# A change to a kernel

A Trainium2 kernel in Tile. Each change is traced through the code before it is run; then its result is given, and at the end why.

## The inputs

From the reference program:

~~~python
D_MODEL = 1024
BATCH = 1
SEQ = 2048
DEPTH = 1
CHUNK = 64
MIX_WIDTH = D_MODEL
LRU_WIDTH = MIX_WIDTH // 2
ATT_WIDTH = MIX_WIDTH - LRU_WIDTH
LRU_BLOCKS = 8
LRU_BLOCK_W = LRU_WIDTH // LRU_BLOCKS
CONV_W = 4
LRU_C = 8.0
ATT_HEADS = 8
ATT_HEAD_DIM = ATT_WIDTH // ATT_HEADS
Q_BLOCK = 128
D_FF = -(-8 * D_MODEL // (3 * 256)) * 256
IN_COLS = 2 * LRU_WIDTH + 3 * ATT_WIDTH
EPS = 1e-6
kernel_name = "hymba_rglru_stickbreaking_block"
_drawn_inputs = setup_inputs
def setup_inputs(seed: int = 0) -> dict:
    key = jax.random.key(seed)
    ks = jax.random.split(key, 20)
    f32 = jnp.float32
    nrm = lambda k, shp, sc: jax.random.normal(k, shp, f32) * sc
    gain = lambda k, shp: 1.0 + 0.05 * jax.random.normal(k, shp, f32)
    x = jax.random.normal(ks[0], (BATCH, SEQ, D_MODEL), f32)
    u = jax.random.uniform(ks[9], (DEPTH, LRU_WIDTH), f32, 0.9, 0.999)
    a0 = u ** (1.0 / LRU_C)
    lru_lambda = jnp.log(a0) - jnp.log1p(-a0)
    return {
        "x": x,
        "norm_mix": gain(ks[1], (DEPTH, D_MODEL)),
        "w_in": nrm(ks[2], (DEPTH, D_MODEL, IN_COLS), D_MODEL ** -0.5),
        "conv_w": nrm(ks[3], (DEPTH, CONV_W, LRU_WIDTH), CONV_W ** -0.5),
        "conv_b": nrm(ks[4], (DEPTH, LRU_WIDTH), 0.01),
        "w_rg": nrm(ks[5], (DEPTH, LRU_BLOCKS, LRU_BLOCK_W, LRU_BLOCK_W), LRU_BLOCK_W ** -0.5),
        "b_rg": nrm(ks[6], (DEPTH, LRU_BLOCKS, LRU_BLOCK_W), 0.01),
        "w_ig": nrm(ks[7], (DEPTH, LRU_BLOCKS, LRU_BLOCK_W, LRU_BLOCK_W), LRU_BLOCK_W ** -0.5),
        "b_ig": nrm(ks[8], (DEPTH, LRU_BLOCKS, LRU_BLOCK_W), 0.01),
        "lru_lambda": lru_lambda,
        "norm_lru_out": gain(ks[10], (DEPTH, LRU_WIDTH)),
        "norm_att_out": gain(ks[11], (DEPTH, ATT_WIDTH)),
        "w_out": nrm(ks[12], (DEPTH, MIX_WIDTH, D_MODEL), MIX_WIDTH ** -0.5),
        "norm_ffn": gain(ks[13], (DEPTH, D_MODEL)),
        "w_ffn_in": nrm(ks[14], (DEPTH, D_MODEL, 2 * D_FF), D_MODEL ** -0.5),
        "w_ffn_out": nrm(ks[15], (DEPTH, D_FF, D_MODEL), D_FF ** -0.5),
        "norm_final": gain(ks[16], (D_MODEL,)),
    }
def setup_inputs(seed=0):
    import zlib
    import numpy as np
    out = dict(_drawn_inputs(seed))
    spreads = {}
    factors = {'b_rg': 38.786, 'b_ig': 32.523}
    for name, (base, spread) in spreads.items():
        noise = np.random.default_rng([zlib.crc32(name.encode()), seed]).standard_normal(out[name].shape)
        drawn = base * np.exp(spread * noise) if base else spread * noise
        out[name] = __import__('jax').numpy.asarray(drawn.astype(out[name].dtype))
    for name, factor in factors.items():
        out[name] = (out[name] * factor).astype(out[name].dtype)
    return out
~~~

## The kernel

This version passes the check below. Parts that the changes do not touch are left out, as marked.

~~~python
import math
from contextlib import ExitStack
import concourse.bass as bass
import concourse.tile as tile
from concourse import mybir
from concourse._compat import with_exitstack
from concourse.masks import make_identity
F32 = mybir.dt.float32
F32R = mybir.dt.float32r
I32 = mybir.dt.int32
AF = mybir.ActivationFunctionType
ALU = mybir.AluOpType
PSUM = bass.MemoryType.PSUM
DRAM = bass.MemoryType.DRAM
P = 128
S = 2048
D = 1024
KD = D // P
LRU = 512
NCT = LRU // P
H = 8
DH = 64
DFF = 2816
NF = DFF // P
GT = 512
HT = 1024
NG = S // GT
TPG = GT // P
NHALF = S // HT
TPH = HT // P
EPS = 1e-6
CONV = 4
WC = 256
SCALE = 1.0 / math.sqrt(DH)
GELU_C = 2.0 * math.sqrt(2.0 / math.pi)
LAGS = (0, 1, 2, 4)
LAGW = 2
BE = 5
UB = 4
AB = 2
WB = 4
# ... lines 42 to 48 stand in the diff
SAVE0 = 2
WAIT = 4
LESS = 4
SUMS = 2
ORDER = (("a11", "b11"), ("s3", "t3"), ("s2", "t2"), ("s1", "t1"), ("a22", "t4"), ("s4", "b22"), ("a12", "b21"))
EARLY = ("b11", "t1", "t2", "t3", "t4")
DOWN = (
    (((0, 0, 1),), ((1, 0, 1), (1, 1, -1))),
    (((1, 0, 1), (0, 0, -1)), ((0, 0, 1), (1, 0, 1))),
    (((0, 1, 1), (1, 1, -1)), ((0, 1, 1), (1, 1, 1))),
    (((1, 1, 1),), ((0, 0, -1), (0, 1, 1))),
    (((0, 0, 1), (1, 1, 1)), ((0, 0, 1), (1, 1, 1))),
    (((0, 0, 1), (0, 1, 1)), ((1, 1, 1),)),
    (((1, 0, 1), (1, 1, 1)), ((0, 0, 1),)),
)
SUMS_A = (((1, 0), (1, 1), 1), ((1, 1), None, 0), ((0, 0), None, 0), ((0, 0), (0, 1), 1), ((0, 0), (1, 1), 1),
          ((1, 0), (0, 0), -1), ((0, 1), (1, 1), -1))
CH = 2
def f32(ap):
    return ap.bitcast(F32)
@with_exitstack
def tile_block(ctx: ExitStack, tc: tile.TileContext, x, w_in, w_out, w_gu, w_dn,
               g_mix, g_ffn, g_y, g_fin, lru_p, w_gate, out):
    nc = tc.nc
    const = ctx.enter_context(tc.tile_pool(name="const", bufs=1))
    dram = ctx.enter_context(tc.tile_pool(name="dram", bufs=1, space=DRAM))
# ... lines 75 to 85 left out
    x2_d = [dram.tile([GT, D], F32, name=f"x2_d{i}") for i in range(NG)]
    h2_d = [[dram.tile([P, GT], F32, name=f"h2_d{i}_{k}") for k in range(KD)] for i in range(NG)]
    t_d = {q: [h2_d[2 + int(q[2]) - 1][k + KD // 2 * (int(q[1]) - 1)] if q[0] == "b" else
               dram.tile([P, GT], F32, name=f"{q}_d{k}") for k in range(KD // 2)] for _, q in ORDER}
    NPAIR = NF // 2
    NCH = -(-NPAIR // CH)
    act_d = [[[dram.tile([P, min(CH, NPAIR - c * CH), GT], F32, name=f"act_d{i}_{p}_{c}") for c in range(NCH)]
              for p in range(len(DOWN))] for i in range(NHALF)]
    smp = ctx.enter_context(tc.tile_pool(name="smp", bufs=2))
    def rsqrt_mean(ss, n, width, name):
        v = smp.tile([P, n], F32, tag=f"v{n}", name=f"{name}_v")
        nc.vector.tensor_scalar(out=v, in0=ss, scalar1=1.0 / width, scalar2=EPS, op0=ALU.mult, op1=ALU.add)
        t = smp.tile([P, n], I32, tag=f"t{n}", name=f"{name}_t")
        nc.vector.tensor_single_scalar(t, v.bitcast(I32), 1, op=ALU.arith_shift_right)
        y = smp.tile([P, n], F32, tag=f"y{n}", name=f"{name}_y", bufs=3)
        nc.vector.tensor_scalar(out=y.bitcast(I32), in0=t, scalar1=-1.0, scalar2=float(0x5F3759DF),
                                op0=ALU.mult, op1=ALU.add)
        nc.vector.tensor_scalar(out=v, in0=v, scalar1=-0.5, scalar2=None, op0=ALU.mult)
        for it in range(3):
            a = smp.tile([P, n], F32, tag=f"a{n}", name=f"{name}_a{it}")
            nc.vector.tensor_tensor(out=a, in0=y, in1=y, op=ALU.mult)
            b = smp.tile([P, n], F32, tag=f"b{n}", name=f"{name}_b{it}")
            nc.vector.tensor_tensor(out=b, in0=a, in1=v, op=ALU.mult)
            y2 = smp.tile([P, n], F32, tag=f"y{n}", name=f"{name}_y{it}", bufs=3)
            nc.vector.scalar_tensor_tensor(out=y2, in0=b, scalar=1.5, in1=y, op0=ALU.add, op1=ALU.mult)
# ... lines 111 to 117 left out
    def mm3(ps, w_hi, w_lo, m_hi, m_lo, first, last, more=False):
        nc.tensor.matmul(ps, lhsT=w_hi, rhs=m_hi, start=first, stop=False, skip_group_check=more)
        nc.tensor.matmul(ps, lhsT=w_hi, rhs=m_lo, start=False, stop=False, skip_group_check=more)
        nc.tensor.matmul(ps, lhsT=w_lo, rhs=m_hi, start=False, stop=last, skip_group_check=more)
    base = ExitStack()
    xp = base.enter_context(tc.tile_pool(name="xp", bufs=4, side="left"))
    htp = base.enter_context(tc.tile_pool(name="htp", bufs=KD, side="left"))
    wp = base.enter_context(tc.tile_pool(name="wp", bufs=WB, side="left"))
    stg = base.enter_context(tc.tile_pool(name="stg", bufs=4, side="left"))
    ps_d = base.enter_context(tc.tile_pool(name="ps_d", bufs=3, space=PSUM, side="left"))
    mix = ExitStack()
    lrp = mix.enter_context(tc.tile_pool(name="lrp", bufs=1, side="right"))
    atp = mix.enter_context(tc.tile_pool(name="atp", bufs=2, side="right"))
    kvp = mix.enter_context(tc.tile_pool(name="kvp", bufs=6, side="right"))
    ps_z = mix.enter_context(tc.tile_pool(name="ps_z", bufs=2, space=PSUM, side="right"))
    ps_t = mix.enter_context(tc.tile_pool(name="ps_t", bufs=2, space=PSUM, side="right"))
    ps_y = mix.enter_context(tc.tile_pool(name="ps_y", bufs=1, space=PSUM, side="right"))
# ... lines 135 to 137 left out
    def load_x(g, parts=1):
        ss = smp.tile([P, TPG, 2], F32, tag="ssx", name=f"ssx{g}")
        xs = []
        for t in range(TPG):
            xt = xp.tile([P, D], F32, tag="xt", name=f"xt{g}_{t}")
            nc.sync.dma_start(out=xt, in_=x[g * GT + t * P:g * GT + (t + 1) * P, :])
            xs.append(xt)
        yield xs
        n = TPG // parts
        for t, xt in enumerate(xs):
            for i in range(2):
                sq = stg.tile([P, GT], F32, tag="s", name=f"sq{g}_{t}_{i}")
                nc.scalar.activation(sq, xt[:, i * 512:(i + 1) * 512], AF.Square, accum_out=ss[:, t, i:i + 1])
                yield xs
            if (t + 1) % n:
                continue
            t0 = t + 1 - n
            s2 = smp.tile([P, n], F32, tag=f"ssy{n}", name=f"ssy{g}_{t}")
            nc.vector.tensor_tensor(out=s2, in0=ss[:, t0:t + 1, 0], in1=ss[:, t0:t + 1, 1], op=ALU.add)
            rs = rsqrt_mean(s2, n, D, f"rx{g}_{t}")
# ... lines 158 to 161 left out
    def make_ht(g, xs):
        hts[g] = []
        for k in range(KD):
            hi = htp.tile([P, GT], F32R, tag="ht_hi", name=f"ht_hi{g}_{k}")
            lo = htp.tile([P, GT], F32R, tag="ht_lo", name=f"ht_lo{g}_{k}")
            hts[g].append((hi, lo))
# ... lines 168 to 171 left out
            nc.vector.scalar_tensor_tensor(out=lo, in0=tp, scalar=gm[:, k:k + 1], in1=f32(hi),
# ... lines 173 to 175 left out
    def load_half(src, name, key, keep):
        hi = wp.tile([P, KD // 2, WC], F32R, tag="w_hi", name=f"{name}_hi")
        lo = wp.tile([P, KD // 2, WC], F32R, tag="w_lo", name=f"{name}_lo")
        if key in kept:
            save(0)
            for t, d in zip((hi, lo), kept[key]):
                nc.sync.dma_start(out=f32(t), in_=d)
            return hi, lo
        raw = wp.tile([P, KD // 2, WC], F32, tag="w_raw", name=f"{name}_raw", bufs=2)
        nc.sync.dma_start(out=raw, in_=src)
        nc.scalar.copy(hi, raw)
        for i in range(KD // 2):
            q = slice(i, i + 1)
            nc.gpsimd.tensor_tensor(out=lo[:, q], in0=raw[:, q], in1=f32(hi[:, q]), op=ALU.subtract)
        if keep:
            kept[key] = [dram.tile([P, KD // 2, WC], F32, name=f"{name}_d{i}") for i in range(2)]
            unsaved.append((hi, lo, *kept[key]))
        save(LATE)
        return hi, lo
    def save(late):
        while len(unsaved) > late:
            hi, lo, hi_d, lo_d = unsaved.pop(0)
            nc.sync.dma_start(out=hi_d, in_=f32(hi))
            nc.sync.dma_start(out=lo_d, in_=f32(lo))
# ... lines 200 to 202 left out
    for g in range(NG):
        for n, (kind, i) in enumerate(GROUPS):
            for j in range(2):
                cg, ks = FIRST[kind] + i, slice(j * KD // 2, (j + 1) * KD // 2)
                queue.append((w_in[cg][:, ks], f"w{g}_{cg}_{j}", (cg, j),
                              g == 0 if n % SAVE0 == 0 else g == 1))
    for g in range(NG):
        for br in range(2):
            for n in range(D // WC):
                queue.append((w_out[n][:, br * KD // 2:(br + 1) * KD // 2], f"wo{g}_{br}_{n}", ("out", br, n), g < NG - 1))
    loaded, taken = [], []
    def next_half():
        taken.append(1)
        while len(loaded) < min(len(taken) + AHEAD, len(queue)):
            loaded.append(load_half(*queue[len(loaded)]))
        return loaded[len(taken) - 1]
    def next_group():
        parts = [next_half(), next_half()]
        return lambda k, cs: (parts[k // (KD // 2)][0][:, k % (KD // 2), cs],
                              parts[k // (KD // 2)][1][:, k % (KD // 2), cs])
    def proj_col(g, cg, c, w, use, mid=None):
        ps = ps_d.tile([P, GT], F32, tag="d", name=f"pj{g}_{cg}_{c}")
        for k in range(KD):
            mm3(ps, *w(k, slice(c * P, (c + 1) * P)), *hts[g][k], k == 0, k == KD - 1)
            if k < KD - 1:
                yield
        use(cg * (WC // P) + c, ps)
# ... lines 230 to 232 left out
    def proj_t(g, cg, use, mid=None):
        w = next_group()
        for c in range(WC // P):
            yield from proj_col(g, cg, c, w, use, mid)
    def keep_qk(g):
        def use(ct, ps):
            hi = stg.tile([P, GT], F32, tag="s", name=f"sh{g}_{ct}")
            lo = stg.tile([P, GT], F32, tag="s", name=f"sl{g}_{ct}")
            nc.scalar.copy(hi.bitcast(F32R), ps)
            nc.vector.tensor_tensor(out=lo, in0=ps, in1=hi, op=ALU.subtract)
# ... lines 243 to 245 left out
            for j, t in ((0, hi), (1, lo)):
                for a in range(2):
                    nc.sync.dma_start(out=dst[2 * hp + a, j], in_=t[a * DH:(a + 1) * DH, :])
        return use
    def proj_v(g, i, mid):
        w = next_group()
        h0 = i * WC // DH
        for t in range(TPG):
            ts = slice(t * P, (t + 1) * P)
            ps = ps_d.tile([P, GT], F32, tag="d", name=f"pv{g}_{i}_{t}")
            for k in range(KD):
                hi, lo = hts[g][k]
                mm3(ps[:, :WC], hi[:, ts], lo[:, ts], *w(k, slice(0, WC)), k == 0, k == KD - 1)
                if k % 2 and k < KD - 1:
                    yield
                if k == KD // 2 and t % 2:
                    yield from mid()
            vt = stg.tile([P, WC // DH, 2, DH], F32, tag="s", name=f"vt{g}_{i}_{t}")
            pv = ps[:, :WC].rearrange("p (h d) -> p h d", d=DH)
# ... lines 265 to 282 left out
    class Pair:
        def __init__(self, g, h, jj, c, kv, prev):
# ... lines 285 to 290 left out
            self.split = None
    def score(p, s):
        qd, kss, _ = p.kv()
        n = p.n[s]
        be = p.be[s] = atp.tile([P, GT], F32, tag="be", name=f"be{p.nm}_{s}", bufs=BE)
        qs = slice((2 * p.jj + s) * P, (2 * p.jj + s + 1) * P)
# ... lines 297 to 308 left out
    def scan(p, s):
        n = p.n[s]
        ur = p.u[s][:, :n + 1][:, ::-1]
        nc.vector.tensor_tensor_scan(out=ur, data0=ur, data1=zero.broadcast_to([P, n + 1]),
                                     initial=1.0 if p.prev is None else p.prev.u[s][:, 0:1],
                                     op0=ALU.mult, op1=ALU.add)
# ... lines 315 to 317 left out
    def turn(p, s):
        nb = p.n[s] // P
        if s == 0:
            ahi = atp.tile([P, TPG, 2, P], F32R, tag="ahi", name=f"ah{p.nm}", bufs=AB)
            alo = atp.tile([P, TPG, 2, P], F32R, tag="alo", name=f"al{p.nm}", bufs=AB)
            p.split = ahi, alo
            if p.n[0] < p.n[1]:
                for t in p.split:
                    nc.gpsimd.memset(f32(t[:, nb, 0, :]), 0.0)
        ahi, alo = p.split
# ... lines 328 to 330 left out
        nc.scalar.copy(ahi[:, :nb, s, :], tp[:, :nb, :])
        nc.vector.tensor_tensor(out=alo[:, :nb, s, :], in0=tp[:, :nb, :], in1=f32(ahi[:, :nb, s, :]),
                                op=ALU.subtract)
    def weigh(p):
        ahi, alo = p.split
        vs = p.kv()[2][p.c]
        nb = p.n[1] // P
        if p.prev is None:
            p.y.append(ps_y.tile([P, 2 * P], F32, tag="y", name=f"y{p.nm}"))
        y = p.y[0]
        for b in range(nb):
            first, last = p.prev is None and b == 0, p.c == 0 and b == nb - 1
            for m, t in enumerate((ahi, alo)):
                nc.tensor.matmul(y, lhsT=vs[:, b, :], rhs=t[:, b].rearrange("p s q -> p (s q)"),
                                 start=first and m == 0, stop=last and m == 1)
# ... lines 346 to 373 left out
    def attention(g):
        first = starts[g] - (LAGS[3] if g == 0 else 0)
        last = starts[g + 1] + (LAGW if g == NG - 1 else 0)
# ... lines 377 to 390 left out
    def drive(steps, fill, n_fill):
        steps = list(steps)
        total = sum(w for w, _ in steps)
        done = at = 0
# ... lines 395 to 401 left out
        for _ in fill:
            pass
    class Lru:
# ... lines 405 to 413 left out
        def conv(self, ct, ps):
# ... lines 415 to 417 left out
            nc.scalar.copy(xpad[:, CONV - 1:CONV - 1 + GT], ps)
# ... lines 419 to 421 left out
            for i in range(1, CONV):
                nc.vector.scalar_tensor_tensor(out=xc, in0=xpad[:, i:i + GT], scalar=lp[:, ct, i:i + 1],
                                               in1=xc, op0=ALU.mult, op1=ALU.add)
# ... lines 425 to 428 left out
            self.late.append((ct, xc, xh, xl))
        def gates(self):
            if not self.late:
                return
            ct, xc, xh, xl = self.late.pop(0)
            e = ct - self.cts[0]
            r, ig = self.r[:, e, :], self.ig[:, e, :]
            for gi, dst in ((0, r), (1, ig)):
                ps = ps_d.tile([P, GT], F32, tag="d", name=f"pg{self.g}_{ct}_{gi}")
                mm3(ps, wg_hi[:, ct, gi, :], wg_lo[:, ct, gi, :], xh, xl, True, True)
                nc.scalar.activation(dst, ps, AF.Sigmoid, bias=lp[:, ct, 5 + gi:6 + gi])
# ... lines 440 to 443 left out
        def recur(self):
# ... lines 445 to 452 left out
            for e in range(len(self.cts)):
                nc.vector.scalar_tensor_tensor(out=ig[:, e, :], in0=r[:, e, :], scalar=1.0, in1=ig[:, e, :],
                                               op0=ALU.add, op1=ALU.mult)
            yield
            for e, ct in enumerate(self.cts):
                nc.vector.tensor_tensor(out=ig[:, e, :], in0=ig[:, e, :], in1=th[:, e, :], op=ALU.mult)
                nc.vector.tensor_tensor_scan(out=ig[:, e, :], data0=r[:, e, :], data1=ig[:, e, :],
                                             initial=hlast[:, ct:ct + 1], op0=ALU.mult, op1=ALU.add)
                nc.vector.tensor_copy(hlast[:, ct:ct + 1], ig[:, e, GT - 1:GT])
                yield
        def piece(self):
            if next(self.todo, self) is not self:
                yield
        def gate(self, ct, ps):
# ... lines 467 to 469 left out
            nc.scalar.copy(gx, ps)
            g2 = stg.tile([P, GT], F32, tag="acc", name=f"g2{nm}", bufs=1)
            nc.scalar.activation(g2, gx, AF.Square, scale=math.sqrt(0.044715))
            nc.vector.scalar_tensor_tensor(out=g2, in0=g2, scalar=1.0, in1=gx, op0=ALU.add, op1=ALU.mult)
# ... lines 474 to 477 left out
    def prep(g):
        rec = xs = None
        rows = iter(())
        def gate_mid():
            nonlocal xs
            for _ in range(4):
                xs = next(rows, xs)
            yield
        for kind, i in GROUPS[:-1]:
# ... lines 487 to 495 left out
            elif kind == "v":
                yield from proj_v(g, i, rec.piece)
            elif kind in "kq":
# ... lines 499 to 503 left out
            if (kind, i) == ("q", 0) and g + 1 < NG:
                rows = load_x(g + 1)
                xs = next(rows)
            if (kind, i) == ("g", 1):
                for xs in rows:
                    pass
                if g == NG - 1:
                    first.append(Mix(0, 0))
                    early = [lrp.tile([P, NCT // 2, GT], F32, tag=t, name=f"y_{t}") for t in ("r", "th")]
                    for c in range(NCT):
                        first.append(early[c // 2][:, c % 2])
                        nc.sync.dma_start(out=first[-1], in_=ylru_d[0][c])
                        first[0].take(c, split=False, yt=first[-1], keep=True)
# ... lines 517 to 524 left out
        turns = make_ht(g + 1, xs) if xs else iter(())
        for k, _ in enumerate(proj_col(g, cg, WC // P - 1, w, keep_qk(g))):
            yield
            if k and xs:
                next(turns, None)
                yield
        for _ in turns:
            yield
    class Mix:
        def __init__(self, g, br):
            self.g, self.br, self.nm = g, br, f"{g}_{br}"
            self.split = []
            self.acc = stg.tile([P, GT], F32, tag="acc", name=f"acc{self.nm}", bufs=1)
        def take(self, c, sums=True, split=True, yt=None, keep=False):
            g, nm, k = self.g, f"{self.nm}_{c}_{int(split)}", self.br * NCT + c
# ... lines 540 to 542 left out
            if split:
                hi = htp.tile([P, GT], F32R, tag="ht_hi", name=f"yhi{nm}")
                lo = htp.tile([P, GT], F32R, tag="ht_lo", name=f"ylo{nm}")
                nc.scalar.activation(hi, yt, AF.Copy, scale=gy[:, k:k + 1])
                nc.vector.scalar_tensor_tensor(out=lo, in0=yt, scalar=gy[:, k:k + 1], in1=f32(hi),
                                               op0=ALU.mult, op1=ALU.subtract)
                self.split.append((hi, lo))
            if sums and c == 0:
                nc.scalar.activation(self.acc, yt, AF.Square)
            elif sums:
                sq = stg.tile([P, GT], F32, tag="s", name=f"ysq{nm}") if keep else yt
                nc.scalar.activation(sq, yt, AF.Square)
                nc.gpsimd.tensor_tensor(out=self.acc, in0=self.acc, in1=sq, op=ALU.add)
        def sums(self):
            pss = ps_d.tile([P, GT], F32, tag="d", name=f"pss{self.nm}")
            for t in range(TPG):
                nc.tensor.matmul(pss[:, t:t + 1], lhsT=self.acc[:, t * P:(t + 1) * P], rhs=ones,
                                 start=True, stop=True)
            ss = smp.tile([P, TPG], F32, tag="ssy", name=f"ssm{self.nm}")
            nc.vector.tensor_copy(ss, pss[:, :TPG])
            self.rs = rsqrt_mean(ss, TPG, LRU, f"ry{self.nm}")
        def run(self, x2, following=None, ready=NCT):
            for n in range(D // GT):
                halves = [next_half(), next_half()]
                ns = slice(n * GT, (n + 1) * GT)
                for t in range(TPG):
                    ts = slice(t * P, (t + 1) * P)
                    po = ps_d.tile([P, GT], F32, tag="d", name=f"po{self.nm}_{n}_{t}")
                    for i, (hi, lo) in enumerate(halves):
                        for c in range(NCT):
                            yh, yl = self.split[c]
                            mm3(po[:, i * WC:(i + 1) * WC], yh[:, ts], yl[:, ts], hi[:, c], lo[:, c],
# ... lines 575 to 577 left out
                    nc.vector.scalar_tensor_tensor(out=x2[t][:, ns], in0=po, scalar=self.rs[:, t:t + 1],
                                                   in1=x2[t][:, ns], op0=ALU.mult, op1=ALU.add)
                    yield
                    if following and (n, t) == (0, TPG // 2 - 1):
                        for c in range(ready):
                            following.take(c)
                    if following and ready == NCT and (n, t) == (1, SUMS):
                        following.sums()
    def load_rows(g):
        x2 = []
        for t in range(TPG):
            xt = xp.tile([P, D], F32, tag="xt", name=f"xo{g}_{t}")
            nc.sync.dma_start(out=xt, in_=x[g * GT + t * P:g * GT + (t + 1) * P, :])
            x2.append(xt)
        return x2
    def store_rows(g, x2):
        ss = smp.tile([P, TPG, 2], F32, tag="ssx", name=f"ssf{g}")
        for t in range(TPG):
            nc.sync.dma_start(out=x2_d[g][t * P:(t + 1) * P, :], in_=x2[t])
            for i in range(2):
                sq = stg.tile([P, GT], F32, tag="s", name=f"sqf{g}_{t}_{i}")
                nc.scalar.activation(sq, x2[t][:, i * 512:(i + 1) * 512], AF.Square, accum_out=ss[:, t, i:i + 1])
        s2 = smp.tile([P, TPG], F32, tag="ssy", name=f"ssg{g}")
        nc.vector.tensor_tensor(out=s2, in0=ss[:, :, 0], in1=ss[:, :, 1], op=ALU.add)
        nc.vector.tensor_copy(rsf[:, g * TPG:(g + 1) * TPG], rsqrt_mean(s2, TPG, D, f"rf{g}"))
    def turn_rows(g, x2):
# ... lines 604 to 609 left out
        for _ in range(REST):
            yield
        for k in range(KD):
# ... lines 613 to 620 left out
    def mix_out(first, *ys):
        jobs = [(g, br) for g in range(NG) for br in range(2)]
# ... lines 623 to 625 left out
        for _ in range(WAIT):
            yield
        x2 = None
        for i, (g, br) in enumerate(jobs[:-1]):
            following = Mix(*jobs[i + 1])
            if br == 0:
                x2 = load_rows(g)
            yield from cur.run(x2, following, NCT if i + 2 < len(jobs) else NCT - 1)
# ... lines 634 to 639 left out
    with tc.manual_schedule(engines={mybir.EngineType.PE}):
        for xs in load_x(0, 2):
            pass
        gm = const.tile([P, KD], F32, name="gm")
        nc.sync.dma_start(out=gm, in_=g_mix)
        gf = const.tile([P, KD], F32, name="gf")
        nc.sync.dma_start(out=gf, in_=g_ffn)
        gy = const.tile([P, KD], F32, name="gy")
# ... lines 648 to 657 left out
        nc.vector.tensor_scalar(out=dn, in0=ey, scalar1=2.0, scalar2=None, op0=ALU.add)
        rc = const.tile([P, NCT], F32, name="rc")
        nc.vector.reciprocal(out=rc, in_=dn)
        s1 = const.tile([P, NCT], F32, name="s1")
        nc.vector.tensor_tensor(out=s1, in0=ey, in1=rc, op=ALU.mult)
        s2 = const.tile([P, NCT], F32, name="s2")
        nc.vector.tensor_tensor(out=s2, in0=s1, in1=s1, op=ALU.mult)
        pol = const.tile([P, NCT], F32, name="pol")
        nc.vector.tensor_scalar(out=pol, in0=s2, scalar1=2.0 / 17, scalar2=2.0 / 15, op0=ALU.mult, op1=ALU.add)
        for n in (13, 11, 9, 7, 5, 3, 1):
# ... lines 668 to 670 left out
            nc.vector.tensor_scalar(out=pol, in0=pt, scalar1=2.0 / n, scalar2=None, op0=ALU.add)
        l1p = const.tile([P, NCT], F32, name="l1p")
        nc.vector.tensor_tensor(out=l1p, in0=pol, in1=s1, op=ALU.mult)
# ... lines 674 to 676 left out
        nc.vector.tensor_tensor(out=sp, in0=ml, in1=l1p, op=ALU.add)
# ... lines 678 to 680 left out
        for _ in make_ht(0, xs):
            pass
# ... lines 683 to 686 left out
        n_out = 2 * TPG * (D // WC)
        drive(attention(NG - 1), mix_out(*first), n_out * (2 * NG - 1) + WAIT + 2 * (KD + REST))
# ... lines 689 to 692 left out
        prp = up_r.enter_context(tc.tile_pool(name="prp", bufs=6, side="right"))
        hca = up_r.enter_context(tc.tile_pool(name="hca", bufs=1, side="right"))
        pools = {}
        tok = {}
        def prep_tokens(half, which):
            for q in which:
                pool = hca if q in EARLY else pools["hcb"]
                tok[q] = [pool.tile([P, KD // 2, GT], F32R, tag=f"{q}_{i}", name=f"{q}_{half}_{i}") for i in range(2)]
            def split(q, kk, src, pool):
                hi, lo = (t[:, kk] for t in tok[q])
                nc.scalar.copy(hi, src)
                (nc.gpsimd if pool else nc.vector).tensor_tensor(out=lo, in0=src, in1=f32(hi), op=ALU.subtract)
            for kk in range(KD // 2):
                def load(j, i):
                    t = prp.tile([P, GT], F32, tag="r", name=f"b{j}{i}_{half}_{kk}_{len(which)}")
                    nc.sync.dma_start(out=t, in_=h2_d[2 * half + i][j * KD // 2 + kk])
                    return t
                if "b11" in which:
                    b11, b12, b22 = load(0, 0), load(0, 1), load(1, 1)
                    split("b11", kk, b11, True)
                    t3 = prp.tile([P, GT], F32, tag="r", name=f"t3_{half}_{kk}")
                    nc.vector.tensor_tensor(out=t3, in0=b22, in1=b12, op=ALU.subtract)
# ... lines 715 to 729 stand in the diff
                    split("b22", kk, load(1, 1), True)
                    split("b21", kk, load(1, 0), False)
                yield
        steps = prep_tokens(0, EARLY)
        tail.sums()
        for i, _ in enumerate(tail.run(tail_x2)):
            if i % 3 == 2:
                next(steps, None)
        store_rows(NG - 1, tail_x2)
        for _ in steps:
            pass
    base.close()
    with tc.manual_schedule(engines={mybir.EngineType.PE}), up_r, ExitStack() as uctx:
        pools["hcb"] = uctx.enter_context(tc.tile_pool(name="hcb", bufs=1, side="left"))
        wrp = uctx.enter_context(tc.tile_pool(name="wrp", bufs=2, side="left"))
        wsp = uctx.enter_context(tc.tile_pool(name="wsp", bufs=WSB, side="left"))
# ... lines 746 to 788 stand in the diff
            def keep(bank, q):
                t = tmp.tile([P, GT], F32, tag="t", name=f"{q}{nm}")
                nc.scalar.copy(t, ps[bank])
                return t
            tks = tok.copy()
            product("a", 0)
            p1 = keep("a", "p1")
            done(0)
            product("c", 1)
            done(1)
            product("a", 2, True)
            u2 = keep("a", "u2")
            u3 = tmp.tile([P, GT], F32, tag="t", name=f"u3{nm}")
            nc.vector.tensor_tensor(out=u3, in0=ps["c"], in1=u2, op=ALU.add)
            done(2)
            product("d", 3)
            use(1, 1, ps["d"], u3)
            done(3)
            product("c", 4, True)
            use(1, 0, ps["c"], u2)
            done(4)
            product("d", 5, True)
            use(0, 1, ps["d"], u2)
            done(5)
            product("b", 6)
            use(0, 0, ps["b"], p1)
            done(6)
        def turn_late(g):
            for c in range(2):
                hn = []
                for t in range(TPG):
# ... lines 820 to 823 left out
                    hn.append(ht)
                yield
                for kc in range(TPG):
                    k = c * TPG + kc
                    tp = ps_u.tile([P, GT], F32, tag="b", name=f"h2t{g}_{k}")
# ... lines 829 to 834 left out
        def turns_late():
            for g in range(2, NG):
                yield from turn_late(g)
            for kk in range(K2):
                def load(j, i):
                    t = prp.tile([P, GT], F32, tag="r", name=f"b{j}{i}_1_{kk}")
                    nc.sync.dma_start(out=t, in_=h2_d[2 + i][j * K2 + kk])
                    return t
                def store(q, t, x, y):
                    nc.gpsimd.tensor_tensor(out=t, in0=x, in1=y, op=ALU.subtract)
                    nc.sync.dma_start(out=t_d[q][kk], in_=t)
                b11, b12, b22, b21 = load(0, 0), load(0, 1), load(1, 1), load(1, 0)
                t3 = prp.tile([P, GT], F32, tag="r", name=f"t3_1_{kk}")
                store("t3", t3, b22, b12)
                store("t1", b12, b12, b11)
                store("t2", b22, b22, b12)
                store("t4", b21, b21, b22)
                yield
        def split_tokens(q):
            tok[q] = [(hca if q in EARLY else pools["hcb"]).tile([P, K2, GT], F32R, tag=f"{q}_{i}", name=f"{q}_1_{i}")
                      for i in range(2)]
            for kk in range(K2):
                t = prp.tile([P, GT], F32, tag="r", name=f"{q}_1_{kk}")
                nc.sync.dma_start(out=t, in_=t_d[q][kk])
                hi, lo = (x[:, kk] for x in tok[q])
# ... lines 860 to 881 stand in the diff
                if j == 0:
                    nc.scalar.activation(c, c, AF.Silu)
                    gates[i, k] = c
                    return
                nc.vector.tensor_tensor(out=c, in0=c, in1=gates[i, k], op=ALU.mult)
                blocks[k, i] = c
                for p, (x, y, sign) in enumerate(SUMS_A):
                    if (p in stored) or x not in blocks or (y and y not in blocks):
                        continue
                    stored.add(p)
                    e = blocks[x]
                    if y:
                        e = tmp.tile([P, GT], F32, tag="e", name=f"e{half}_{fp}_{p}", bufs=EB)
# ... lines 895 to 904 stand in the diff
        gfin = x2p.tile([P, D], F32, name="gfin")
        nc.sync.dma_start(out=gfin, in_=g_fin.broadcast_to([P, D]))
        x2s = {}
        def rows(half):
# ... lines 909 to 937 stand in the diff
                eng.tensor_tensor(out=lo, in0=src, in1=f32(hi), op=ALU.subtract)
                out.append((hi, lo))
            return out
        def add(half, p, t, ps):
            x2 = rows(half)
            for i, k, sign in DOWN[p][1]:
                xs = x2[i * TPG + t][:, k * GT:(k + 1) * GT]
                if sign > 0:
                    nc.vector.tensor_tensor(out=xs, in0=ps, in1=xs, op=ALU.add)
                else:
                    nc.vector.tensor_tensor(out=xs, in0=xs, in1=ps, op=ALU.subtract)
        def finish(half, t0, n, ss, os, parts):
            x2 = rows(half)
            for t in range(t0, t0 + n):
                for c in parts:
                    cs = slice(c * GT, (c + 1) * GT)
# ... lines 954 to 960 stand in the diff
            s2 = smp.tile([P, n], F32, tag=f"ssp{n}", name=f"ssp{half}_{t0}")
            nc.vector.tensor_tensor(out=s2, in0=ss[:, t0:t0 + n, 0], in1=ss[:, t0:t0 + n, 1], op=ALU.add)
            rs = rsqrt_mean(s2, n, D, f"ro{half}_{t0}")
            for t in range(t0, t0 + n):
# ... lines 965 to 971 stand in the diff
                        nc.scalar.activation(os[t, c], os[t, c], AF.Copy, scale=r)
# ... lines 973 to 1012 stand in the diff
    def chan(v):
        return np.asarray(v).reshape(-1, P).T
    def cols(w, n):
        k, m = w.shape
        return w.reshape(k // P, P, m // n, n).transpose(2, 1, 0, 3)
    w_gu = np.stack([cols(w_ffn_in[0][:, :DFF], P), cols(w_ffn_in[0][:, DFF:], P)], axis=1)
    lru_p = np.stack([chan(conv_w[0, i]) for i in range(CONV)]
                     + [chan(conv_b[0]), chan(b_rg[0]), chan(b_ig[0]), chan(lru_lambda[0])], axis=2)
    w_gate = np.zeros((P, NCT, 2, P), w_rg.dtype)
    b = LRU // w_rg.shape[1]
    for ct in range(NCT):
        for gi, w in enumerate((w_rg, w_ig)):
            for a in range(P // b):
                w_gate[a * b:(a + 1) * b, ct, gi, a * b:(a + 1) * b] = w[0, ct * (P // b) + a]
    return {
        "x": x[0],
        "w_in": cols(w_in[0], WC),
        "w_out": cols(w_out[0], WC),
        "w_gu": w_gu,
        "w_dn": w_ffn_out[0],
# ... lines 1033 to 1035 left out
        "g_fin": norm_final.reshape(1, D),
# ... lines 1037 to 1039 left out
def kernel(**inputs):
# ... lines 1041 to 1045 left out
    for name, a in _lay_out(**{k: np.asarray(v) for k, v in inputs.items()}).items():
        a = np.ascontiguousarray(a)
        arrays[f"in_{name}"] = a
        args.append(nc.dram_tensor(f"in_{name}", a.shape, mybir.dt.from_np(a.dtype), kind="ExternalInput").ap())
    out = nc.dram_tensor("out_0", (S, D), F32, kind="ExternalOutput").ap()
# ... lines 1051 to 1053 left out
    return r.results[0]["out_0"].reshape(1, S, D)
~~~

## The check

Each version is built for the chip and then run in the instruction-level simulator with its race detector on. The run must end, and the outputs must be finite and agree with the reference within bounds. A version can fail by a data race, a semaphore race, a deadlock, NaN or inf, wrong values, a read of memory that it has not written, or a refusal by the build. The simulator fills memory that was never written with NaN and refuses most reads of bytes that still belong to an earlier tile. Tile gives a tile its slot at its first write; tiles of one tag take their slots in the order in which the code first writes them, while other ready work may be reordered; a deadlock over slots is found when the kernel is built. The race detector takes semaphore waits and drains, with what follows from them, as order. Queue order serves between TensorE's matmuls and transposes, except in the row-tile case below; on another engine it does not order a compute instruction's write after an earlier compute instruction's read, whatever the distance. It also counts as data races, when nothing orders them, two engines on one PSUM bank and 32-partition quadrant, reads included; two matmuls from different row tiles of one tiling mode into one bank and quadrant; and two Pool instructions in which different Q7 cores both read or both write the same 16 partitions, the cores being counted from each operand's start partition. A wait on an engine's compute instruction covers its earlier compute instructions. Most reads of SBUF or PSUM bytes last written under another tensor's name are refused, padding included.

## Change 1, to the kernel above

~~~diff
--- before.py
+++ after.py
@@ -42,7 +42,7 @@
 WSB = 6
 CB = 8
 EB = 2
-OB = 8
+OB = 12
 REST = 8
 AHEAD = 2
 LATE = 2
@@ -715,15 +715,11 @@
                     split("t3", kk, t3, True)
                     yield
                     nc.vector.tensor_tensor(out=b12, in0=b12, in1=b11, op=ALU.subtract)
-                    if "b22" in which:
-                        split("b22", kk, b22, True)
                     nc.vector.tensor_tensor(out=b22, in0=b22, in1=b12, op=ALU.subtract)
                     split("t2", kk, b22, False)
                     yield
                     split("t1", kk, b12, False)
                     b21 = load(1, 0)
-                    if "b21" in which:
-                        split("b21", kk, b21, True)
                     nc.vector.tensor_tensor(out=b21, in0=b21, in1=b22, op=ALU.subtract)
                     split("t4", kk, b21, False)
                 else:
@@ -746,43 +742,57 @@
         tmp = uctx.enter_context(tc.tile_pool(name="tmp", bufs=3, side="left"))
         ps_u = uctx.enter_context(tc.tile_pool(name="ps_u", bufs=2, space=PSUM, side="left"))
         K2 = KD // 2
-        def prep_weights(nm, fp, j):
-            r = []
-            for i in range(2):
-                t = wrp.tile([P, KD, P], F32, tag="raw", name=f"r{nm}_{i}")
-                nc.sync.dma_start(out=t, in_=w_gu[2 * fp + i, j])
-                r.append(t)
+        jobs = [(half, fp, j) for half in range(NHALF) for fp in range(NF // 2) for j in range(2)]
+        raws = {}
+        def load_weights(n):
+            if n < len(jobs):
+                raws[n] = []
+                for i in range(2):
+                    t = wrp.tile([P, KD, P], F32, tag="raw", name=f"r{n}_{i}")
+                    nc.sync.dma_start(out=t, in_=w_gu[2 * jobs[n][1] + i, jobs[n][2]])
+                    raws[n].append(t)
+        def prep_weights(n, w):
+            if n not in raws:
+                return
+            r = raws.pop(n)
             a11, a12, a21, a22 = r[0][:, :K2], r[0][:, K2:], r[1][:, :K2], r[1][:, K2:]
-            w = {}
             def split(q, src, pool):
-                hi = wsp.tile([P, K2, P], F32R, tag="hi", name=f"{q}h{nm}")
-                lo = wsp.tile([P, K2, P], F32R, tag="lo", name=f"{q}l{nm}")
+                hi = wsp.tile([P, K2, P], F32R, tag="hi", name=f"{q}h{n}")
+                lo = wsp.tile([P, K2, P], F32R, tag="lo", name=f"{q}l{n}")
                 nc.scalar.copy(hi, src)
                 (nc.gpsimd if pool else nc.vector).tensor_tensor(out=lo, in0=src, in1=f32(hi), op=ALU.subtract)
                 w[q] = hi, lo
             def new(q, x, y, op):
-                t = wrp.tile([P, K2, P], F32, tag="s", name=f"{q}s{nm}", bufs=3)
+                t = wrp.tile([P, K2, P], F32, tag="s", name=f"{q}s{n}", bufs=3)
                 nc.vector.tensor_tensor(out=t, in0=x, in1=y, op=op)
                 return t
-            hi = wsp.tile([P, KD, P], F32R, tag="hi2", name=f"a1h{nm}", bufs=2)
-            lo = wsp.tile([P, KD, P], F32R, tag="lo2", name=f"a1l{nm}", bufs=2)
+            hi = wsp.tile([P, KD, P], F32R, tag="hi2", name=f"a1h{n}", bufs=2)
+            lo = wsp.tile([P, KD, P], F32R, tag="lo2", name=f"a1l{n}", bufs=2)
             nc.scalar.copy(hi, r[0])
             nc.gpsimd.tensor_tensor(out=lo, in0=r[0], in1=f32(hi), op=ALU.subtract)
             w["a11"], w["a12"] = (hi[:, :K2], lo[:, :K2]), (hi[:, K2:], lo[:, K2:])
+            yield
             s3 = new("s3", a11, a21, ALU.subtract)
+            s1 = new("s1", a21, a22, ALU.add)
             split("s3", s3, True)
-            s1 = new("s1", a21, a22, ALU.add)
+            yield
             s2 = new("s2", s1, a11, ALU.subtract)
             split("s2", s2, False)
+            yield
             split("s1", s1, False)
+            yield
             split("a22", a22, True)
             nc.vector.tensor_tensor(out=s2, in0=a12, in1=s2, op=ALU.subtract)
+            yield
             split("s4", s2, True)
-            return w
+            load_weights(n + 1)
+            yield
         def quad(nm, w, use, done=None):
-            ps = {q: ps_u.tile([P, GT], F32, tag=q, name=f"ps{q}{nm}") for q in "abcd"}
+            ps = {}
             def product(bank, n, more=False):
                 wq, tq = ORDER[n]
+                if not more:
+                    ps[bank] = ps_u.tile([P, GT], F32, tag=bank, name=f"ps{bank}{nm}")
                 for k in range(K2):
                     mm3(ps[bank], w[wq][0][:, k], w[wq][1][:, k], tks[tq][0][:, k], tks[tq][1][:, k],
                         not more and k == 0, not more and k == K2 - 1, more)
@@ -860,22 +870,25 @@
                 nc.scalar.copy(hi, t)
                 (nc.gpsimd if kk == 1 else nc.vector).tensor_tensor(out=lo, in0=t, in1=f32(hi), op=ALU.subtract)
         turns = turns_late()
-        jobs = [(half, fp, j) for half in range(NHALF) for fp in range(NF // 2) for j in range(2)]
         gates = {}
-        def job_name(half, fp, j):
-            return f"{half}_{fp}_{j}"
         late = tuple(t for _, t in ORDER if t not in EARLY)
-        ahead = prep_weights(job_name(*jobs[0]), *jobs[0][1:])
+        load_weights(0)
+        ahead = {}
+        for _ in prep_weights(0, ahead):
+            pass
         for _ in prep_tokens(0, late):
             pass
         for n, (half, fp, j) in enumerate(jobs):
-            w = ahead
+            w, ahead = ahead, {}
             blocks, stored = {}, set()
-            if n:
-                next(turns, None)
-                next(turns, None)
-            if n + 1 < len(jobs):
-                ahead = prep_weights(job_name(*jobs[n + 1]), *jobs[n + 1][1:])
+            parts = prep_weights(n + 1, ahead)
+            swap = n + 1 < len(jobs) and jobs[n + 1][0] != half
+            def done(i):
+                next(parts, None)
+                if i in (1, 4) and n:
+                    next(turns, None)
+                if swap:
+                    split_tokens(ORDER[i][1])
             def use(i, k, ps, part):
                 c = tmp.tile([P, GT], F32, tag="c", name=f"c{half}_{fp}_{j}_{i}{k}", bufs=CB)
                 nc.vector.tensor_tensor(out=c, in0=ps, in1=part, op=ALU.add)
@@ -895,10 +908,9 @@
                         nc.gpsimd.tensor_tensor(out=e, in0=blocks[x], in1=blocks[y],
                                                 op=ALU.add if sign > 0 else ALU.subtract)
                     nc.sync.dma_start(out=act_d[half][p][fp // CH][:, fp % CH], in_=e)
-            swap = n + 1 < len(jobs) and jobs[n + 1][0] != half
-            quad(job_name(half, fp, j), w, use, (lambda i: split_tokens(ORDER[i][1])) if swap else (lambda i: None))
+            quad(f"{half}_{fp}_{j}", w, use, done)
     with tc.manual_schedule(engines={mybir.EngineType.PE}), ExitStack() as dctx:
-        bp = dctx.enter_context(tc.tile_pool(name="bp", bufs=3, side="left"))
+        bp = dctx.enter_context(tc.tile_pool(name="bp", bufs=2, side="left"))
         x2p = dctx.enter_context(tc.tile_pool(name="x2p", bufs=1, side="left"))
         op = dctx.enter_context(tc.tile_pool(name="op", bufs=OB, side="left"))
         ps_w = dctx.enter_context(tc.tile_pool(name="ps_w", bufs=8, space=PSUM, side="left"))
@@ -909,29 +921,32 @@
             if half not in x2s:
                 x2s[half] = []
                 for t in range(TPH):
-                    xt = x2p.tile([P, D], F32, tag=f"x2_{t}", name=f"x2_{half}_{t}")
+                    xt = x2p.tile([P, D], F32, tag=f"x2_{half}_{t}", name=f"x2_{half}_{t}")
                     gt = half * TPH + t
                     nc.sync.dma_start(out=xt, in_=x2_d[gt // TPG][gt % TPG * P:(gt % TPG + 1) * P, :])
                     x2s[half].append(xt)
             return x2s[half]
-        def operands(half, p, c):
+        def operands(p, c):
             m = min(CH, NPAIR - c * CH)
-            nm = f"{half}_{p}_{c}"
+            nm = f"{p}_{c}"
             ta = DOWN[p][0]
-            sa = bp.tile([P, m, GT], F32, tag="act", name=f"act{nm}")
-            nc.sync.dma_start(out=sa, in_=act_d[half][p][c])
             bb = []
             for j, k, _ in ta:
-                t = bp.tile([P, m, GT], F32, tag="raw", name=f"dr{nm}_{j}{k}", bufs=6)
+                t = bp.tile([P, m, GT], F32, tag="raw", name=f"dr{nm}_{j}{k}", bufs=4)
                 r0 = c * CH * 2 * P
                 src = w_dn[r0:r0 + 2 * m * P, k * GT:(k + 1) * GT].rearrange("(m j p) c -> j p m c", j=2, p=P)
                 nc.sync.dma_start(out=t, in_=src[j])
                 bb.append(t)
+            aa = []
+            for half in range(NHALF):
+                sa = bp.tile([P, m, GT], F32, tag="act", name=f"act{half}_{nm}", bufs=3)
+                nc.sync.dma_start(out=sa, in_=act_d[half][p][c])
+                aa.append(sa)
             sb = bb[0]
             if len(ta) == 2:
                 nc.vector.tensor_tensor(out=sb, in0=bb[0], in1=bb[1], op=ALU.add if ta[1][2] > 0 else ALU.subtract)
             out = []
-            for q, src, eng in (("a", sa, nc.gpsimd), ("b", sb, nc.vector)):
+            for q, src, eng in (("b", sb, nc.vector), ("a0", aa[0], nc.gpsimd), ("a1", aa[1], nc.gpsimd)):
                 hi = bp.tile([P, m, GT], F32R, tag=f"{q}hi", name=f"{q}hi{nm}")
                 lo = bp.tile([P, m, GT], F32R, tag=f"{q}lo", name=f"{q}lo{nm}")
                 nc.scalar.copy(hi, src)
@@ -954,7 +969,7 @@
                     sq = op.tile([P, GT], F32, tag="sq", name=f"sqo{half}_{t}_{c}", bufs=1)
                     nc.scalar.activation(sq, x2[t][:, cs], AF.Square, accum_out=ss[:, t, c:c + 1])
                     o = os[t, c] = op.tile([P, GT], F32, tag="o", name=f"o{half}_{t}_{c}")
-                    if (t, c) != (TPG - 1, 0):
+                    if (half, t, c) != (NHALF - 1, TPG - 1, 0):
                         nc.gpsimd.tensor_tensor(out=o, in0=x2[t][:, cs], in1=gfin[:, cs], op=ALU.mult)
         def write(half, t0, n, ss, os):
             x2 = rows(half)
@@ -965,7 +980,7 @@
                 for c in range(2):
                     cs = slice(c * GT, (c + 1) * GT)
                     r = rs[:, t - t0:t - t0 + 1]
-                    if (t, c) == (TPG - 1, 0):
+                    if (half, t, c) == (NHALF - 1, TPG - 1, 0):
                         nc.vector.scalar_tensor_tensor(out=os[t, c], in0=x2[t][:, cs], scalar=r, in1=gfin[:, cs],
                                                        op0=ALU.mult, op1=ALU.mult)
                     elif c == 1:
@@ -973,40 +988,44 @@
                     else:
                         nc.vector.tensor_scalar(out=os[t, c], in0=os[t, c], scalar1=r, scalar2=None, op0=ALU.mult)
                     nc.sync.dma_start(out=out[half * HT + t * P:half * HT + (t + 1) * P, cs], in_=os[t, c])
-        work = [(half, p, c) for half in range(NHALF) for p in range(len(DOWN)) for c in range(NCH)]
-        ready = [operands(*w) for w in work[:2]]
+        work = [(p, c) for p in range(len(DOWN)) for c in range(NCH)]
+        ready = [operands(*w) for w in work[:1]]
         pss = {}
-        for n, (half, p, c) in enumerate(work):
-            (ahi, alo), (bhi, blo) = ready.pop(0)
-            if n + 2 < len(work):
-                ready.append(operands(*work[n + 2]))
-            if c == 0:
+        ss = [smp.tile([P, TPH, 2], F32, tag=f"sso{half}", name=f"sso{half}", bufs=1) for half in range(NHALF)]
+        os = [{} for _ in range(NHALF)]
+        for n, (p, c) in enumerate(work):
+            (bhi, blo), *a = ready.pop(0)
+            if n + 1 < len(work):
+                ready.append(operands(*work[n + 1]))
+            last = c == NCH - 1
+            for half in range(NHALF):
+                ahi, alo = a[half]
                 rows(half)
-                if p == 0:
-                    ss = smp.tile([P, TPH, 2], F32, tag="sso", name=f"sso{half}", bufs=1)
-                    os = {}
-            last = c == NCH - 1
-            for t in range(TPG):
-                if c == 0:
-                    pss[t] = ps_w.tile([P, GT], F32, tag="w", name=f"pw{half}_{p}_{t}")
-                ts = slice(t * P, (t + 1) * P)
-                m = min(CH, NPAIR - c * CH)
-                for i in range(m):
-                    mm3(pss[t], ahi[:, i, ts], alo[:, i, ts], bhi[:, i], blo[:, i],
-                        c == 0 and i == 0, last and i == m - 1)
-                if not last:
-                    continue
-                add(half, p, t, pss[t])
-                if p == len(DOWN) - 1:
-                    finish(half, t, 1, ss, os, (0,))
-                    if t >= TPG - 2:
-                        write(half, *((0, TPG - 1) if t == TPG - 2 else (t, 1)), ss, os)
-            if last and p == len(DOWN) - 2:
+                for t in range(TPG):
+                    if c == 0:
+                        pss[half, t] = ps_w.tile([P, GT], F32, tag="w", name=f"pw{half}_{p}_{t}")
+                    ps = pss[half, t]
+                    ts = slice(t * P, (t + 1) * P)
+                    m = min(CH, NPAIR - c * CH)
+                    for i in range(m):
+                        mm3(ps, ahi[:, i, ts], alo[:, i, ts], bhi[:, i], blo[:, i],
+                            c == 0 and i == 0, last and i == m - 1)
+                    if not last:
+                        continue
+                    add(half, p, t, ps)
+                    if p == len(DOWN) - 1:
+                        finish(half, t, 1, ss[half], os[half], (0,))
+                        if half == 0 and t == TPG - 1:
+                            write(half, 0, TPG, ss[half], os[half])
+                        elif half and t >= TPG - 2:
+                            write(half, *((0, TPG - 1) if t == TPG - 2 else (t, 1)), ss[half], os[half])
+            if p == len(DOWN) - 1 and c < NHALF:
                 for t in range(TPG, TPH):
-                    finish(half, t, 1, ss, os, (0, 1))
+                    finish(c, t, 1, ss[c], os[c], (0, 1))
                     if t % 2:
-                        write(half, t - 1, 2, ss, os)
-                finish(half, 0, TPG, ss, os, (1,))
+                        write(c, t - 1, 2, ss[c], os[c])
+            if p == len(DOWN) - 1 and NHALF <= c < 2 * NHALF:
+                finish(c - NHALF, 0, TPG, ss[c - NHALF], os[c - NHALF], (1,))
 def _lay_out(x, norm_mix, w_in, conv_w, conv_b, w_rg, b_rg, w_ig, b_ig, lru_lambda, norm_lru_out, norm_att_out,
              w_out, norm_ffn, w_ffn_in, w_ffn_out, norm_final):
     import numpy as np
~~~

### Trace

1. Hunks in order.
- `OB` 8 to 12: tag "o".
- `prep_tokens`: two inner branches removed.
- `prep_weights` becomes a generator; `load_weights` takes over tag "raw" (bufs 2); s1 is formed earlier (tag "s", bufs 3); tags hi/lo (6), hi2/lo2 (2).
- `quad`: PSUM tiles created inside `product`; two tiles of tag "a" and two of "d" per quad.
- Job loop: `done` drives weight preparation, `turns` and `split_tokens`.
- `bp` bufs 3 to 2; `x2p` tags per half.
- `operands`: both halves per call, raw bufs 4, act bufs 3, tags b/a0/a1.
- `finish`/`write`: special case for half 1 only.
- Down loop: work is (p, c), 8 accumulators, `ss` per half, finish calls moved.

2. Removed branches. They sit under `"b11" in which`, so `which` is EARLY, which holds neither "b22" nor "b21". They never ran, so no wait goes with them.

3. Generator count. `prep_weights` has six yields and `quad` calls `done` seven times. done(0) does hi2/lo2, (1) s3, s1 and split s3, (2) s2, (3) split s1, (4) a22 and s4, (5) split s4 and `load_weights(n + 1)`, (6) exhausts it. For n+1 = 44, `if n not in raws: return` ends it. Job 0 is drained up front, which loads raws[1]. Each w is complete before its quad starts.

4. Raw slots. r{n+1} is loaded after every reader of r{n} is traced: the last are `split("a22")` and `in0=a12`, at done(4). Those readers need hi/lo slots, tested next. Tag "s" gets three tiles per job in three slots, and each old tile's last reader lies one job back.

5. Tag hi/lo, 6 slots, 5 tiles per job in the order s3, s2, s1, a22, s4. Quad n reads s3 in product 1, s2 in 2, s1 in 3, a22 in 4, s4 in 5. Five are live at the start, one slot is free. New s3 is written at done(1), s2 at done(2), s1 at done(3), a22 at done(4), s4 at done(5), each after the product that frees its namesake. hi2 has two slots: a1h{n+1} at done(0) replaces a1h{n-1}, last read in product 6 of quad n-1. No cycle.

6. PSUM in `quad`. Non-`more` products are a(0), c(1), d(3), b(6); `more` products are a(2), c(4), d(5). So the step 1 line is wrong: one tile per tag per quad, as before. Four tags × 2 bufs = 8 banks. Each `more` product finds `ps[bank]` already set.

7. Can `turn_late`'s tile `tp` (tag "b") starve? It is now written at done(1) and done(4). psb of quad n is created at product 6 and released by `use(0, 0, ...)`. Two slots hold psb{n-1}, already read, and one `tp`. The later psb{n} waits only on an earlier `tp` evacuation; those lines are left out. PE order follows the trace, so every wait points backwards.

8. Does `turns` finish before the swap? The yields inside the `kc` loop are left out. Two `next` calls per job from n=1 match the old rate. The swap is at n=21, so 40 calls precede its done(0), where the old code had 42. With one yield per `kc`: 2 groups × 2 × (1+4) = 20, plus 4 = 24 steps, done at n=12. The margin is 16 calls. At the swap `split_tokens(ORDER[i][1])` follows product i, the sole reader of that token, and `tks = tok.copy()` keeps the old tiles for quad 21.

9. In its `kk` loop `turns_late` holds five "r" tiles of 6 within one step and traces their readers before `yield`. Interleaving with weight preparation on Pool adds no shared slot.

10. SBUF in the down phase, per partition. A [P,2,512] fp32 tile is 4096 B.
- bp: raw 4 + act 3 + six hi/lo tags × 2 = 19 tiles, 77,824 B. Before: 6+3+12 = 21 tiles, 86,016 B.
- x2p: 16 × 4096 + gfin 4096 = 69,632 B. Before: 36,864 B.
- op: 12 × 2048 + 2048 = 26,624 B.
The sum is 174,080 B, 170 KiB. The Trainium skill, "SBUF — State Buffer", gives about 208 KiB usable, leaving 38 KiB for `const` and `smp`. `up_r` exits with the previous `with`. The printed `const` and `smp` tiles are small columns; some are left out.

11. Down-phase PSUM. pss[half, t] is 8 tiles in 8 slots. At p+1, c=0, pw0_{p+1}_0 needs a slot whose `add` was traced at p, c=5. Those adds depend on matmuls earlier in PE order and on x2 loads. Between them on VectorE stands `operands(work[n+1])`, traced before the matmuls of n, writing the hi/lo slot of n-1, whose readers are matmuls n-1. Everything points backwards. start is set at c=0, i=0 and stop at c=5, where NPAIR=11, NCH=6, m=1.

12. Operand slots. act: 2 tiles per call in 3 slots; the fourth waits for the split of the first, traced in the previous call. raw: at most 2 per call in 4. The unpacking `(bhi, blo), *a` matches the order b, a0, a1. Names are unique: `a0hi{p}_{c}`, `act{half}_{nm}`. GpSimd reads only SBUF operands, all starting at partition 0.

13. Are moved `finish` calls reading final values? x2 index is (i, k). Rows i=1: updates come from p=0 (both k), p=1 (1,0), p=2 (1,1), p=3 (1,1), p=4 (1,1), p=5 (1,1); p=6 touches (0,0) only. So rows 4..7 are final after p=5 and are finished at p=6, c=0 (half 0) and c=1 (half 1). Block (0,1) is last updated at p=3 and is finished at c=2 and c=3. Block (0,0) is finished after `add` at p=6, c=5. Every read follows its last add.

14. `ss` and `os` coverage. Half 0 at c=5: columns 0 for t=0..3 are written, then `write(0, 0, 4)` reads both columns, column 1 from c=2. os[3,0] of half 0 now gets the GpSimd multiply and then the `tensor_scalar` path. For half 1, (3,0) skips the multiply and `scalar_tensor_tensor` makes its first write. The two conditions agree. n=4 creates smp tags `ssp4`, and `v4`, `y4` already exist with shape [P,4].

15. Tag "o", 12 slots. c=0: four tiles, written out, four more, written out. c=1 likewise. c=2 and c=3 leave 4+4 = 8 tiles live until c=5. Half 0 at c=5 adds four before `write(0,0,4)`: 12 live, exactly OB. That write stores 8 tiles and frees them. Half 1 holds 4, adds three, writes, then takes the last. The stores freeing slots depend on no later "o" write. The count fits with zero spare.

16. x2 tiles now have unique tags, each loaded once from x2_d before the first `add`, since `rows(half)` precedes the t loop.

17. Weighing. No fault was found in slots, banks, values or coverage. Residual risks are the unseen yields of `turn_late` and the unseen part of `const`. The riskiest new access is the twelfth live "o" tile at half 0, t=3, closed by `OB = 12`. The version is expected to pass.

Verdict before the run: it passes the check (chance of passing: 85 in 100).

### Result

The version passed the check. It also gave the right result on a Trainium2 chip.

## Why change 1 passed

A near version deadlocked:

~~~text
DeadlockException: Deadlock detected!
Tile x2_1_0_22988 (needed by I-22989, InstDMACopy from kernel.py::926) is waiting for a slot of tag 'x2_0' of pool 'x2p' (bufs=1); all of that tag's slots are held by x2_0_0_22944.
Tile x2_1_1_22990 (needed by I-22991, InstDMACopy from kernel.py::926) is waiting for a slot of tag 'x2_1' of pool 'x2p' (bufs=1); all of that tag's slots are held by x2_0_1_22946.
Tile x2_1_2_22992 (needed by I-22993, InstDMACopy from kernel.py::926) is waiting for a slot of tag 'x2_2' of pool 'x2p' (bufs=1); all of that tag's slots are held by x2_0_2_22948.
[cut]
~~~

From that version to this one:

~~~diff
--- before.py
+++ after.py
@@ -922,5 +922,5 @@
                 x2s[half] = []
                 for t in range(TPH):
-                    xt = x2p.tile([P, D], F32, tag=f"x2_{t}", name=f"x2_{half}_{t}")
+                    xt = x2p.tile([P, D], F32, tag=f"x2_{half}_{t}", name=f"x2_{half}_{t}")
                     gt = half * TPH + t
                     nc.sync.dma_start(out=xt, in_=x2_d[gt // TPG][gt % TPG * P:(gt % TPG + 1) * P, :])
~~~

The new down loop calls `rows(half)` for both halves inside every `(p, c)` trip, so all 16 x2 tiles are live from the first trip until their `finish` calls at p=6. That needs 16 slots. `x2p` has `bufs=1`, and `tag=f"x2_{half}_{t}"` gives each tile its own tag and slot.

The near version kept `tag=f"x2_{t}"`: 8 slots for 16 tiles. The message shows `x2_1_0_22988` waiting for tag 'x2_0', held by `x2_0_0_22944`. That holder is released only after its last reader, half 0's `finish(half, t, 1, ss[half], os[half], (0,))` for t=0 at p=6, c=5. The printed part of the message does not give the rest of the cycle. The likely path: `add(1, 0, t, ps)` needs the half 1 tiles and holds four of the 8 `ps_w` banks, and p=1 needs eight.

The deciding rule, from the code and the message: tiles of one tag that are live together cannot outnumber that tag's `bufs`. The kernel before the change had the same shared tag. It was protected by `half` being the outermost index of `work`, so half 0 was written out first. Tile found the deadlock while building, so no program existed.

Tag "o" is also tight: 4+4+4 = 12 tiles are live at half 0, t=3, against `OB = 12`. A smaller `OB` is not run.

The trace in hindsight. The forecast was right. Step 16 decided it by noting the unique x2 tags, though it did not run the shared-tag case, and step 17 ranked tag "o" as riskiest. Step 1 is false in "two tiles of tag "a" and two of "d" per quad": it is one per tag, as step 6 corrected. Step 13 is false in "p=3 (1,1)": `DOWN[3][1]` updates (0,0) and (0,1) and leaves rows i=1 alone; its conclusion on rows 4..7 holds, since p=5 is their last update. Steps 7 and 8 rested on left-out lines; "one yield per `kc`" was a guess, so 24 steps and the margin of 16 remain unconfirmed. Step 10 could not total `const` and `smp`. The pass settles both open doubts: `turns` finishes in time and SBUF fits.

To carry over. When a loop interchange moves an outer index inward so that tiles of two halves live at once, recount the live tiles of every tag against its `bufs`, including long-lived `bufs=1` tags that were shared across that index.
